# A change to a kernel

A Trainium2 kernel in Tile. Each change is traced through the code before it is run; then its result is given, and at the end why.

## The inputs

From the reference program:

~~~python
D_MODEL = 1024
BATCH = 1
SEQ = 512
DEPTH = 2
D_FF = ((8 * D_MODEL // 3 + 127) // 128) * 128
FFN_HALF = 0.5
N_SUB = 3
ML_HEADS = 4
ML_QK = D_MODEL // 2
ML_V = D_MODEL
ML_DK = ML_QK // ML_HEADS
ML_DV = ML_V // ML_HEADS
ML_CHUNK = 64
ML_IN = 2 * ML_QK + 2 * ML_V + 2 * ML_HEADS
MB_EXPAND = 2
MB_DI = MB_EXPAND * D_MODEL
MB_HEADDIM = 64
MB_HEADS = MB_DI // MB_HEADDIM
MB_GROUPS = 4
MB_HPG = MB_HEADS // MB_GROUPS
MB_STATE = 128
MB_CONV = 4
MB_CHUNK = 128
MB_CONV_DIM = MB_DI + 2 * MB_GROUPS * MB_STATE
MB_IN = 2 * MB_DI + 2 * MB_GROUPS * MB_STATE + MB_HEADS
N_MLSTM_LAYERS = (DEPTH + 1) // 2
N_MAMBA_LAYERS = DEPTH // 2
EPS = 1e-6
kernel_name = "hybrid_mlstm_mamba2_macaron_adaln"
_drawn_inputs = setup_inputs
def setup_inputs(seed: int = 0) -> dict:
    key = jax.random.key(seed)
    ks = jax.random.split(key, 24)
    D = D_MODEL
    nrm = lambda k, shape, fan_in: jax.random.normal(k, shape, jnp.float32) * (fan_in ** -0.5)
    u_dt = jax.random.uniform(ks[17], (N_MAMBA_LAYERS, MB_HEADS), jnp.float32)
    dt0 = jnp.exp(u_dt * (math.log(0.1) - math.log(1e-3)) + math.log(1e-3))
    ig_b = 0.5 * jax.random.normal(ks[12], (N_MLSTM_LAYERS, ML_HEADS), jnp.float32)
    fg_b = 3.0 + 3.0 * jax.random.uniform(ks[13], (N_MLSTM_LAYERS, ML_HEADS), jnp.float32)
    return {
        "x": jax.random.normal(ks[0], (BATCH, SEQ, D), jnp.float32),
        "c": jax.random.normal(ks[1], (BATCH, D), jnp.float32),
        "ada_w": 0.5 * nrm(ks[2], (DEPTH, D, 3 * N_SUB * D), D),
        "ada_b": 0.02 * jax.random.normal(ks[3], (DEPTH, 3 * N_SUB * D), jnp.float32),
        "norm_pre": 1.0 + 0.1 * jax.random.normal(ks[4], (DEPTH, N_SUB, D), jnp.float32),
        "norm_post": 1.0 + 0.1 * jax.random.normal(ks[5], (DEPTH, N_SUB, D), jnp.float32),
        "ffn_w1": nrm(ks[6], (DEPTH, 2, D, D_FF), D),
        "ffn_w3": nrm(ks[7], (DEPTH, 2, D, D_FF), D),
        "ffn_w2": nrm(ks[8], (DEPTH, 2, D_FF, D), D_FF),
        "ml_w_in": nrm(ks[9], (N_MLSTM_LAYERS, D, ML_IN), D),
        "ml_b_gate": jnp.concatenate([ig_b, fg_b], axis=-1),
        "ml_norm_w": 1.0 + 0.1 * jax.random.normal(ks[10], (N_MLSTM_LAYERS, ML_V), jnp.float32),
        "ml_w_out": nrm(ks[11], (N_MLSTM_LAYERS, ML_V, D), ML_V),
        "mb_w_in": nrm(ks[14], (N_MAMBA_LAYERS, D, MB_IN), D),
        "mb_conv_w": nrm(ks[15], (N_MAMBA_LAYERS, MB_CONV, MB_CONV_DIM), MB_CONV),
        "mb_conv_b": 0.02 * jax.random.normal(ks[16], (N_MAMBA_LAYERS, MB_CONV_DIM), jnp.float32),
        "mb_dt_bias": dt0 + jnp.log(-jnp.expm1(-dt0)),
        "mb_A_log": jnp.log(jax.random.uniform(ks[18], (N_MAMBA_LAYERS, MB_HEADS), jnp.float32, 1.0, 16.0)),
        "mb_D": 1.0 + 0.1 * jax.random.normal(ks[19], (N_MAMBA_LAYERS, MB_HEADS), jnp.float32),
        "mb_norm_w": 1.0 + 0.1 * jax.random.normal(ks[20], (N_MAMBA_LAYERS, MB_DI), jnp.float32),
        "mb_w_out": nrm(ks[21], (N_MAMBA_LAYERS, MB_DI, D), MB_DI),
    }
def setup_inputs(seed=0):
    import zlib
    import numpy as np
    out = dict(_drawn_inputs(seed))
    spreads = {}
    factors = {'mb_conv_b': 8.0, 'mb_D': 2.941}
    for name, (base, spread) in spreads.items():
        noise = np.random.default_rng([zlib.crc32(name.encode()), seed]).standard_normal(out[name].shape)
        drawn = base * np.exp(spread * noise) if base else spread * noise
        out[name] = __import__('jax').numpy.asarray(drawn.astype(out[name].dtype))
    for name, factor in factors.items():
        out[name] = (out[name] * factor).astype(out[name].dtype)
    return out
~~~

## The kernel

This version passes the check below. Parts that the changes do not touch are left out, as marked.

~~~python
from contextlib import ExitStack
import concourse.bass as bass
import concourse.tile as tile
from concourse import mybir
from concourse.masks import make_identity
from concourse._compat import with_exitstack
F32 = mybir.dt.float32
F32R = mybir.dt.float32r
BF16 = mybir.dt.bfloat16
AF = mybir.ActivationFunctionType
ALU = mybir.AluOpType
P = 128
T = 512
D = 1024
ND = D // P
FF = 2816
NF = FF // P
NSUB = 3
DEPTH = 2
EPS = 1e-6
BIG = 1e30
# ... lines 22 to 33 stand in the diff
    pool = lambda name, bufs=1, **k: ctx.enter_context(tc.tile_pool(name=name, bufs=bufs, **k))
# ... lines 35 to 48 stand in the diff
    tt = nc.vector.tensor_tensor
    ts = nc.vector.tensor_scalar
    stt = nc.vector.scalar_tensor_tensor
    matmul = nc.tensor.matmul
    def slot(dt=F32, name="sl"):
        return slp.tile([P, T], dt, tag="sl", name=name)
    def tmp(dt=F32, name="tmp", n=T):
        return tmpp.tile([P, n], dt, tag="tmp", name=name)
    def ps_mm():
        return mm.tile([P, T], F32, tag="mm", name="mm")
    def ps_aux():
        return aux.tile([P, T], F32, tag="aux", name="aux")
    def load_const(name):
        ap = i[name]
        t = const.tile(list(ap.shape), F32, name="c_" + name)
# ... lines 64 to 73 stand in the diff
    eps_t = const.tile([P, 1], F32, name="eps_t")
    nc.vector.memset(eps_t, EPS)
    ones = const.tile([P, P], F32, name="ones")
    nc.vector.memset(ones, 1.0)
    ones_b = const.tile([P, 1], BF16, name="ones_b")
    nc.vector.memset(ones_b, 1.0)
    ident = const.tile([P, P], F32, name="ident")
# ... lines 81 to 95 stand in the diff
        matmul(ps, stat[1], mov[0], start=False, stop=last)
    def split(dst_h, dst_l, src):
        act(dst_h, src, AF.Copy)
        tt(dst_l, src, dst_h.bitcast(F32), ALU.subtract)
    A, SH, G = {}, {}, {}
    adaq = []
    def ada_kind(l, s, kind):
        st = {}
        def step(kc):
            raw = rawp.tile([P, 1024], F32, tag="raw", name="raw")
            nc.sync.dma_start(raw, i["ada_w"][l, s * 3 + kind, kc])
            if kc == 0:
                st["acc"] = accp.tile([P, 1024], F32, tag="acc", name="acc")
                ts(st["acc"], raw, csil[:, 0:1], None, ALU.mult)
            else:
                stt(st["acc"], raw, csil[:, kc:kc + 1], st["acc"], ALU.mult, ALU.add)
            if kc == ND - 1:
                acc = st["acc"]
                parts = [tmp(BF16, "adas", 1024) for _ in range(3)]
                act(parts[0], acc, AF.Copy)
                tt(acc, acc, parts[0], ALU.subtract)
                act(parts[1], acc, AF.Copy)
                tt(parts[2], acc, parts[1], ALU.subtract)
                ps = ps_aux()
                for j in range(ND):
# ... lines 121 to 123 left out
                c0 = (l * 9 + s * 3 + kind) * ND
                n0 = (l * 3 + s) * ND
                r = const.tile([P, ND], F32, name=f"mod{l}{s}{kind}")
                tt(r, ps[:, :ND], ada_b[:, c0:c0 + ND], ALU.add)
                if kind == 0:
                    SH[l, s] = r
                elif kind == 1:
                    stt(r, r, 1.0, n_pre[:, n0:n0 + ND], ALU.add, ALU.mult)
                    A[l, s] = r
                else:
                    stt(r, r, 0.5 if s != 1 else 1.0, n_post[:, n0:n0 + ND], ALU.mult, ALU.mult)
                    G[l, s] = r
        for kc in range(ND):
            adaq.append(lambda kc=kc: step(kc))
    def pump(n):
        for _ in range(min(n, len(adaq))):
            adaq.pop(0)()
    for l in range(DEPTH):
# ... lines 142 to 147 stand in the diff
        r0 = tmp(name="r0")[:, :w]
# ... lines 149 to 238 stand in the diff
        act(e, e, AF.Exp, scale=-1.0)
        ts(acc, e, LOG1P[-1], None, ALU.mult)
        for c in LOG1P[-2::-1]:
            stt(acc, acc, c, e, ALU.add, ALU.mult)
        return acc
    def split_rows(src):
        t = slot(F32R, "rows")
        act(t[0:32], src, AF.Copy)
        tt(t[32:64], src, t[0:32].bitcast(F32), ALU.subtract)
        return t
# ... lines 249 to 276 stand in the diff
            ts(fg, fg, ml_bf, 0.0, ALU.add, ALU.min)
            tt(fg, fg, acc, ALU.subtract)
            b = slot(name="b")[0:32]
            row_ones = slot(name="row_ones")[0:32]
            nc.gpsimd.memset(row_ones, 1.0)
            nc.vector.tensor_tensor_scan(b, row_ones, fg, 0.0, ALU.mult, ALU.add)
            tt(ig, ig, b, ALU.subtract)
            m = fg
            nc.vector.tensor_tensor_scan(m, ig, ig, 0.0, ALU.max, ALU.max)
            ts(m, m, -1.0, None, ALU.mult)
            tt(b, m, b, ALU.subtract)
            self.nM = split_rows(m)
            self.nm = split_rows(b)
            ps = ps_aux()
            for c in range(4):
                nc.tensor.transpose(ps[:, c * 32:(c + 1) * 32], ig[:, c * P:(c + 1) * P], ident[0:32, 0:32])
# ... lines 293 to 310 stand in the diff
            k, q = self.k[h], self.q[h]
            pm = ps_aux()
            matmul(pm, pick(h), self.nM[0:64], start=True, stop=True)
            pd = ps_aux()
            matmul(pd, pick(h), self.nM[0:64], start=True, stop=False)
            matmul(pd, ident_r, mask_r, start=False, stop=True)
            st = []
            for c in range(4):
                t = slot(name="st")
                bias = self.aT[:, c * 32 + h:c * 32 + h + 1]
                act(t[:, c * P:(c + 1) * P], pd[:, c * P:(c + 1) * P], AF.Exp, bias=bias)
                if c < 3:
                    act(t[:, (c + 1) * P:], pm[:, (c + 1) * P:], AF.Exp, bias=bias)
                st.append(t)
            for c in range(4):
                ps = ps_aux()
                matmul(ps[:, c * P:], k[:, c * P:(c + 1) * P], q[:, c * P:], start=True, stop=True)
                tt(st[c][:, c * P:], ps[:, c * P:], st[c][:, c * P:], ALU.mult)
            den, num = ps_aux(), [ps_aux(), ps_aux()]
            for c in range(4):
                for j in range(3):
                    if j == 0:
                        lhs, dst = ones, den
                    else:
                        o = (c % 2) * 256 + (j - 1) * P
                        lhs, dst = vt[c // 2][:, o:o + P], num[j - 1]
                    matmul(dst[:, c * P:], lhs, st[c][:, c * P:], start=c == 0, stop=c == 3)
            pn = ps_aux()
            matmul(pn, pick(h), self.nm[0:64], start=True, stop=True)
            em = tmp(name="em")
            act(em, pn, AF.Exp)
            stt(em, den, -1.0, em, ALU.mult, ALU.max)
            tt(em, den, em, ALU.max)
            nc.vector.reciprocal(em, em)
            ss = None
            hs = []
            for j in range(2):
                t = slot(name="h")
                tt(t, num[j], em, ALU.mult)
                ss = sq_add(ss, t, T)
                hs.append(t)
            r = rstat(ss, T, 1.0 / 256)
# ... lines 353 to 389 stand in the diff
            acc = softplus_tail(dt, mb_dtb, 32)
            ts(dt, dt, mb_dtb, 0.0, ALU.add, ALU.max)
            tt(dt, dt, acc, ALU.add)
            row_mask = slot(name="row_mask")[0:32]
            nc.gpsimd.memset(row_mask, 1.0)
            nc.gpsimd.memset(row_mask[:, 0:T:P], 0.0)
            a = slot(name="a")[0:32]
            w = slot(name="ws")[0:32]
            ts(w, dt, mb_A, None, ALU.mult)
            nc.vector.tensor_tensor_scan(a, row_mask, w, 0.0, ALU.mult, ALU.add)
            self.ar = split_rows(a)
            al = const.tile([32, 4], F32, name="al")
            nc.vector.tensor_copy(al, a[:, P - 1:T:P])
            for c in range(4):
                act(w[:, c * P:(c + 1) * P], a[:, c * P:(c + 1) * P], AF.Exp, scale=-1.0, bias=al[:, c:c + 1])
            tt(w, w, dt, ALU.mult)
            el = const.tile([32, 4], F32, name="el")
            act(el, al, AF.Exp)
            ed = const.tile([32, P], F32, name="ed")
            for c in range(4):
                ts(ed[:, c * 32:(c + 1) * 32], ident[0:32, 0:32], el[:, c:c + 1], None, ALU.mult)
            ps = ps_aux()
            matmul(ps[:, :P], ones[0:32, :], ed, start=True, stop=True)
            for q, src in enumerate((a, dt, w)):
                for c in range(4):
                    nc.tensor.transpose(ps[:, (q + 1) * P + c * 32:(q + 1) * P + (c + 1) * 32],
                                        src[:, c * P:(c + 1) * P], ident[0:32, 0:32])
            self.cols = slot(name="cols")
# ... lines 418 to 436 stand in the diff
            for k in (2, 1, 0):
                s = 3 - k
                stt(t[:, s:], ps[:, :T - s], w(k), t[:, s:], ALU.mult, ALU.add)
            th = tmp(name="th")
# ... lines 441 to 453 stand in the diff
            for c in range(4):
                cs = slice(c * P, (c + 1) * P)
                matmul(ps[:, cs], Bf[:, cs], Cf[:, cs], start=True, stop=True)
            gs = slot(name="gs")
            act(gs, ps, AF.Copy)
            ps = ps_aux()
            for c in range(4):
                nc.tensor.transpose(ps[:, c * P:(c + 1) * P], Bf[:, c * P:(c + 1) * P], ident)
            bt = slot(name="bt")
            act(bt, ps, AF.Copy)
            v8 = lambda ap: ap.rearrange("p (h e) -> p h e", e=64)
            b8 = lambda ap: ap.unsqueeze(2).to_broadcast([P, 8, 64])
            xdt, state = [], [None]
            for c in range(4):
                ps = ps_aux()
                for j in range(4):
                    nc.tensor.transpose(ps[:, j * P:(j + 1) * P], xs[j][:, c * P:(c + 1) * P], ident)
                t = slot(name="xdt")
                tt(v8(t), v8(ps), b8(col(2, c)), ALU.mult)
                xdt.append(t)
                if c < 3:
                    w = tmp(name="xw")
                    tt(v8(w), v8(ps), b8(col(3, c)), ALU.mult)
                    ps = ps_aux()
                    matmul(ps, bt[:, c * P:(c + 1) * P], w, start=True, stop=True)
                    t = slot(name="state")
                    if c == 0:
                        act(t, ps, AF.Copy)
                    else:
                        tt(v8(t), v8(state[c]), b8(col(0, c)), ALU.mult)
                        tt(t, t, ps, ALU.add)
                    state.append(t)
# ... lines 486 to 493 stand in the diff
                    hh = 2 * j + e
                    h = g * 8 + hh
                    pa = ps_aux()
                    matmul(pa, pick(h), self.ar[0:64], start=True, stop=False)
                    matmul(pa, ident_r, mask_r, start=False, stop=True)
                    w = slot(name="w")
                    for c in range(4):
                        act(w[:, c * P:(c + 1) * P], pa[:, c * P:(c + 1) * P], AF.Exp,
                            bias=cols[:, P + c * 32 + h:P + c * 32 + h + 1])
                    tt(w, w, gs, ALU.mult)
                    for c in range(4):
                        matmul(yp[e * 64:(e + 1) * 64, c * P:(c + 1) * P], xdt[c][:, hh * 64:(hh + 1) * 64],
                               w[:, c * P:(c + 1) * P], start=True, stop=True)
                pa = ps_aux()
                matmul(pa[:, P:], pair[:, j * P:(j + 1) * P], self.ar[0:64, P:], start=True, stop=True)
                ea = tmp(name="ea")
                act(ea[:, P:], pa[:, P:], AF.Exp)
                yi = ps_aux()
                for c in range(1, 4):
# ... lines 513 to 552 stand in the diff
    ml_nw = load_const("ml_nw")
    mb_dtb = load_const("mb_dtb")
    mb_A = load_const("mb_A")
    mb_cw = load_const("mb_cw")
    mb_cb = load_const("mb_cb")
    mb_D = load_const("mb_D")
    mb_nw = load_const("mb_nw")
    for t in (ml_nw, mb_cw, mb_cb, mb_nw):
        nc.gpsimd.tensor_scalar(t, t, 0.5, None, ALU.mult)
    act(mb_A, mb_A, AF.Exp)
    nc.gpsimd.tensor_scalar(mb_A, mb_A, -1.0, None, ALU.mult)
    ident_r = const.tile([P, P], F32R, name="ident_r")
    nc.gpsimd.tensor_copy(ident_r, ident)
    mask_f = slot(name="mask_f")
    nc.gpsimd.memset(mask_f, 0.0)
    mask_v = mask_f.rearrange("p (c t) -> p c t", t=P)
    nc.gpsimd.affine_select(out=mask_v, in_=mask_v, compare_op=ALU.is_ge, fill=-BIG, base=0,
                            pattern=[[0, 4], [1, P]], channel_multiplier=-1)
    mask_r = const.tile([P, T], F32R, name="mask_r")
    nc.gpsimd.tensor_copy(mask_r, mask_f)
    sel_f = const.tile([64, 32], F32, name="sel_f")
# ... lines 574 to 660 stand in the diff
    g = {k: np.asarray(v) for k, v in inputs.items()}
    def stat(w, m=P):
        k, n = w.shape[-2:]
        w = w.reshape(w.shape[:-2] + (k // P, P, n // m, m))
# ... lines 665 to 681 stand in the diff
    gate[:, 32:36] = w[:, 3076:3080]
    r["ml_wg"] = stat(gate, 64)[0]
    r["ml_wkq"] = stat(np.concatenate([w[:, 512:1024], w[:, 0:512]], axis=1))
    r["ml_wv"] = c(stat(w[:, 1024:2048], 256).reshape(4, P, 2, 1024).transpose(0, 2, 1, 3))
    r["ml_wo"] = stat(w[:, 2048:3072])
    b = np.zeros((32, 1), np.float32)
    b[0:4, 0] = g["ml_b_gate"][0, 0:4]
    r["ml_bi"] = b
    b = np.zeros((32, 1), np.float32)
# ... lines 691 to 697 stand in the diff
    r["mb_wdt"] = stat(w[:, 5120:5152], 32)[0]
    r["mb_cw"] = c(g["mb_conv_w"][0].reshape(4, 24, P).transpose(2, 1, 0).reshape(P, 96))
    r["mb_cb"] = cols(g["mb_conv_b"][0])
    r["mb_dtb"] = c(g["mb_dt_bias"][0].reshape(32, 1))
# ... lines 702 to 709 stand in the diff
    import concourse.bacc as bacc
    from concourse.bass_utils import run_bass_kernel_spmd
    nc = bacc.Bacc("TRN2", target_bir_lowering=False, num_devices=1, dynamic_dma_scratch_size=1024)
    arrays, aps = {}, {}
# ... lines 714 to 722 stand in the diff
~~~

## The check

Each version is built for the chip and then run in the instruction-level simulator with its race detector on. The run must end, and the outputs must be finite and agree with the reference within bounds. A version can fail by a data race, a semaphore race, a deadlock, NaN or inf, wrong values, a read of memory that it has not written, or a refusal by the build. The simulator fills memory that was never written with NaN and refuses most reads of bytes that still belong to an earlier tile. Tile gives a tile its slot at its first write; tiles of one tag take their slots in the order in which the code first writes them, while other ready work may be reordered; a deadlock over slots is found when the kernel is built.

## Change 1, to the kernel above

~~~diff
--- before.py
+++ after.py
@@ -22,12 +22,13 @@
 FULL = (0, T)
 HA = (0, T // 2)
 HB = (T // 2, T)
+NT = T // P
 LOG1P = [1.0, -0.49999892711639404, 0.33329710364341736, -0.24951615929603577,
          0.1966327428817749, -0.1526966691017151, 0.10543623566627502,
          -0.05637361481785774, 0.019542528316378593, -0.0031760570127516985]
-W2_STAG = 3
-F_STAG = 5
-MLO_STAG = 4
+W2_TAIL = 5
+F_STAG = 4
+KQ_STAG = 5
 @with_exitstack
 def trunk(ctx: ExitStack, tc: tile.TileContext, i: dict, out: bass.AP):
     nc = tc.nc
@@ -35,14 +36,15 @@
     const = pool("const")
     xp = pool("xp")
     hmp = pool("hmp", 16)
-    ygp = pool("ygp", 8)
+    ygp = pool("ygp", 4)
+    growp = pool("growp", 1)
     slp = pool("slp", 44)
-    rawp = pool("rawp", 5)
+    rawp = pool("rawp", 4)
     whp = pool("whp", 3)
     wlp = pool("wlp", 3)
-    tmpp = pool("tmpp", 5)
+    tmpp = pool("tmpp", 6)
     accp = pool("accp", 1)
-    ssp = pool("ssp", 2)
+    smallp = pool("smallp", 4)
     mm = pool("mm", 4, space=bass.MemoryType.PSUM)
     aux = pool("aux", 4, space=bass.MemoryType.PSUM)
     act = nc.scalar.activation
@@ -64,10 +66,10 @@
         nc.sync.dma_start(t, ap)
         return t
     c_in = load_const("c")
-    xT = []
-    for d in range(ND):
-        t = xp.tile([P, T], F32, name=f"x{d}")
-        xT.append(t)
+    x = []
+    for t in range(NT):
+        x.append(xp.tile([P, D], F32, name=f"x{t}"))
+        nc.sync.dma_start(x[t], i["x"][t])
     ada_b = load_const("ada_b")
     n_pre = load_const("norm_pre")
     n_post = load_const("norm_post")
@@ -81,15 +83,27 @@
     make_identity(nc, ident)
     csil = const.tile([P, ND], F32, name="csil")
     act(csil, c_in, AF.Silu)
-    def unit(src, n):
+    def unit(src, n=1024, hold=False):
         raw = rawp.tile([P, 1024], F32, tag="raw", name="raw")
         nc.sync.dma_start(raw[:, :n], src)
-        hi = whp.tile([P, 1024], F32R, tag="wh", name="wh")
-        lo = wlp.tile([P, 1024], F32R, tag="wl", name="wl")
+        if hold:
+            step = T
+            his = [slot(F32R, "wh") for _ in range(-(-n // T))]
+            los = [slot(F32R, "wl") for _ in range(-(-n // T))]
+        else:
+            step = 1024
+            his = [whp.tile([P, 1024], F32R, tag="wh", name="wh")]
+            los = [wlp.tile([P, 1024], F32R, tag="wl", name="wl")]
         with tc.high_priority():
-            act(hi[:, :n], raw[:, :n], AF.Copy)
-            tt(lo[:, :n], raw[:, :n], hi[:, :n].bitcast(F32), ALU.subtract)
-        return hi, lo
+            for q, (hi, lo) in enumerate(zip(his, los)):
+                a, b = q * step, min(q * step + step, n)
+                act(hi[:, :b - a], raw[:, a:b], AF.Copy)
+                tt(lo[:, :b - a], raw[:, a:b], hi[:, :b - a].bitcast(F32), ALU.subtract)
+        def part(a, w):
+            q = a // step
+            c = slice(a - q * step, a - q * step + w)
+            return his[q][:, c], los[q][:, c]
+        return part
     def mm3(ps, stat, mov, first, last):
         matmul(ps, stat[0], mov[0], start=first, stop=False)
         matmul(ps, stat[0], mov[1], start=False, stop=False)
@@ -142,6 +156,10 @@
         for s in range(NSUB):
             for kind in (1, 0, 2):
                 ada_kind(l, s, kind)
+    def newton(out, r0, v):
+        tt(v, v, r0, ALU.mult)
+        tt(v, v, r0, ALU.mult)
+        stt(out, v, 1.5, r0, ALU.add, ALU.mult)
     def rstat(src, w, scale):
         ps = ps_aux()
         matmul(ps[:, :w], ones, src, start=True, stop=True)
@@ -149,90 +167,153 @@
         v = tmp(name="v")[:, :w]
         act(r0, ps[:, :w], AF.Abs_reciprocal_sqrt, scale=scale, bias=eps_t)
         ts(v, ps[:, :w], -0.5 * scale, -0.5 * EPS, ALU.mult, ALU.add)
-        tt(v, v, r0, ALU.mult)
-        tt(v, v, r0, ALU.mult)
-        stt(r0, v, 1.5, r0, ALU.add, ALU.mult)
+        newton(r0, r0, v)
         return r0
-    def pre(l, s, sl, hm):
-        a, b = sl
-        w = b - a
-        ss = None
-        for d in range(ND):
-            ss = sq_add(ss, xT[d][:, a:b], w)
-        r = rstat(ss, w, 1.0 / D)
-        for d in range(ND):
-            u = tmp(name="u")[:, :w]
-            stt(u, xT[d][:, a:b], A[l, s][:, d:d + 1], r, ALU.mult, ALU.mult)
-            act(hm[0][d][:, a:b], u, AF.Identity, bias=SH[l, s][:, d:d + 1])
-            stt(hm[1][d][:, a:b], u, SH[l, s][:, d:d + 1], hm[0][d][:, a:b].bitcast(F32),
-                ALU.add, ALU.subtract)
+    def rcol(mean):
+        st = smallp.tile([P, 4], F32, tag="rc", name="rc")
+        r0, v, w, r = (st[:, q:q + 1] for q in range(4))
+        act(r0, mean, AF.Abs_reciprocal_sqrt, bias=eps_t)
+        ts(v, mean, EPS, -0.5, ALU.add, ALU.mult)
+        ts(w, v, r0, r0, ALU.mult, ALU.mult)
+        ts(r, w, 1.5, r0, ALU.add, ALU.mult)
+        return r
     def sq_add(ss, src, w):
         if ss is None:
-            ss = ssp.tile([P, T], F32, tag="ss", name="ss")[:, :w]
+            ss = tmp(name="ss")[:, :w]
             act(ss, src, AF.Square)
             return ss
         q = tmp(name="sq")[:, :w]
         act(q, src, AF.Square)
         tt(ss, ss, q, ALU.add)
         return ss
+    class Pre:
+        def __init__(self, l, s):
+            self.l, self.s = l, s
+            self.hm = [[hmp.tile([P, T], F32R, tag="hm", name="hm") for _ in range(ND)] for _ in range(2)]
+            self.pt = None
+        def tok(self, t, scr):
+            st = smallp.tile([P, 2], F32, tag="st", name="st")
+            act(scr, x[t], AF.Square, accum_out=st[:, 0:1])
+            ts(st[:, 1:2], st[:, 0:1], 1.0 / D, None, ALU.mult)
+            r = rcol(st[:, 1:2])
+            act(scr, x[t], AF.Identity, scale=r)
+            if t % 2 == 0:
+                self.pt = [ps_aux() for _ in range(ND // 2)]
+            for d in range(ND):
+                o = (d % 2) * 256 + (t % 2) * P
+                nc.tensor.transpose(self.pt[d // 2][:, o:o + P], scr[:, d * P:(d + 1) * P], ident)
+            if t % 2:
+                self.half(HB if t == 3 else HA)
+        def half(self, sl):
+            a, b = sl
+            for d in range(ND):
+                src = self.pt[d // 2][:, (d % 2) * 256:(d % 2) * 256 + 256]
+                A_, S_ = A[self.l, self.s][:, d:d + 1], SH[self.l, self.s][:, d:d + 1]
+                v = tmp(name="hv")[:, :256]
+                act(v, src, AF.Identity, scale=A_, bias=S_)
+                act(self.hm[0][d][:, a:b], src, AF.Identity, scale=A_, bias=S_)
+                tt(self.hm[1][d][:, a:b], v, self.hm[0][d][:, a:b].bitcast(F32), ALU.subtract)
+    def new_yg():
+        return [ygp.tile([P, D], F32, tag="yg", name="yg") for _ in range(NT)]
     class Post:
-        def __init__(self, l, s, yg):
-            self.g, self.yg, self.ss = G[l, s], yg, {}
-        def chunk(self, d, sl, src):
-            a, b = sl
-            if sl == FULL:
-                for h in (HA, HB):
-                    self.chunk(d, h, src[:, h[0]:h[1]])
+        def __init__(self, l, s, nxt=None, yg=None):
+            self.yg = yg or new_yg()
+            self.nxt = nxt
+            self.pre = None
+            self.ssq = smallp.tile([P, 2 * NT], F32, tag="ssq", name="ssq")
+            self.grow = growp.tile([P, D], F32, tag="grow", name="grow")
+            for c in range(2):
+                ps = ps_aux()
+                for d in range(4):
+                    k = 4 * c + d
+                    matmul(ps[:, d * P:(d + 1) * P], G[l, s][:, k:k + 1].to_broadcast([P, P]), ident,
+                           start=True, stop=True)
+                act(self.grow[:, c * T:(c + 1) * T], ps, AF.Copy)
+        def evac(self, t, c, src):
+            q = tmp(name="sq")
+            cs = slice(c * T, (c + 1) * T)
+            act(q, src, AF.Square, accum_out=self.ssq[:, 2 * t + c:2 * t + c + 1])
+            tt(self.yg[t][:, cs], src, self.grow[:, cs], ALU.mult)
+        def finish(self, t):
+            m = smallp.tile([P, 1], F32, tag="m", name="m")
+            ts(m, self.ssq[:, 2 * t:2 * t + 1], self.ssq[:, 2 * t + 1:2 * t + 2], 1.0 / D, ALU.add, ALU.mult)
+            r = rcol(m)
+            stt(x[t], self.yg[t], r, x[t], ALU.mult, ALU.add)
+            if self.nxt is None:
+                nc.sync.dma_start(out[t], x[t])
                 return
-            self.ss[sl] = sq_add(self.ss.get(sl), src, b - a)
-            act(self.yg[d][:, a:b], src, AF.Identity, scale=self.g[:, d:d + 1])
-        def finish(self, sl):
-            a, b = sl
-            r = rstat(self.ss[sl], b - a, 1.0 / D)
-            for d in range(ND):
-                y = self.yg[d][:, a:b]
-                tt(y, y, r, ALU.mult)
-                tt(xT[d][:, a:b], xT[d][:, a:b], y, ALU.add)
-    def new_hm():
-        return [[hmp.tile([P, T], F32R, tag="hm", name="hm") for _ in range(ND)] for _ in range(2)]
-    def new_yg():
-        return [ygp.tile([P, T], F32, tag="yg", name="yg") for _ in range(ND)]
-    def proj(ps, src, hm, sl, m=P):
+            if self.pre is None:
+                self.pre = Pre(*self.nxt)
+            self.pre.tok(t, self.yg[t])
+    def proj(ps, wt, hm, sl, m=P):
         a, b = sl
-        hi, lo = unit(src, ND * m)
         for k in range(ND):
-            c = slice(k * m, (k + 1) * m)
-            mm3(ps[:m, a:b], (hi[:, c], lo[:, c]), (hm[0][k][:, a:b], hm[1][k][:, a:b]),
-                k == 0, k == ND - 1)
+            mm3(ps[:m, a:b], wt(k * m, m), (hm[0][k][:, a:b], hm[1][k][:, a:b]), k == 0, k == ND - 1)
+    def out_main(y, units, acts, first, last):
+        n = len(units)
+        for u, src in enumerate(units):
+            wt = unit(src)
+            for e in range(2):
+                ah, al = acts[2 * u + e]
+                for t in range(NT):
+                    c = slice(t * P, (t + 1) * P)
+                    mm3(y[t], (ah[:, c], al[:, c]), wt(e * T, T), first and u == 0 and e == 0,
+                        last and u == n - 1 and e == 1)
+    def out_tail(ys, groups, first, done):
+        held = [[unit(src, hold=True) for src in units] for units, _ in groups]
+        for t in range(NT):
+            c = slice(t * P, (t + 1) * P)
+            for (units, acts), wts, y in zip(groups, held, ys):
+                p = y[t]() if callable(y[t]) else y[t]
+                n = len(acts)
+                for k, (ah, al) in enumerate(acts):
+                    mm3(p, (ah[:, c], al[:, c]), wts[k // 2]((k % 2) * T, T), first and k == 0, k == n - 1)
+                done(t, p)
+    def out_proj(units, acts, tail, post):
+        n = len(acts) // 2
+        y = [ps_aux() for _ in range(NT)]
+        out_main(y, [units[0, u] for u in range(n)], acts, True, True)
+        for t in range(NT):
+            post.evac(t, 0, y[t])
+        y = [ps_mm() for _ in range(NT)]
+        m = n - tail
+        out_main(y, [units[1, u] for u in range(m)], acts[:2 * m], True, False)
+        def done(t, p):
+            post.evac(t, 1, p)
+            post.finish(t)
+        out_tail([y], [([units[1, u] for u in range(m, n)], acts[2 * m:])], m == 0, done)
     class Ffn:
         def __init__(self, l, h):
             self.l, self.h, self.s = l, h, 2 * h
-            self.g = {}
-        n_out = ND
-        stag_out = W2_STAG
+            self.g, self.w = {}, {}
+        def weights(self, f, hold=False):
+            self.w[f] = [unit(i["w13"][self.l, self.h, f, q], hold=hold) for q in range(2)]
         def tile_in(self, f, sl, hm):
             a, b = sl
-            p1, p3 = ps_mm(), ps_mm()
-            proj(p1, i["w13"][self.l, self.h, f, 0], hm, sl)
-            proj(p3, i["w13"][self.l, self.h, f, 1], hm, sl)
+            if f not in self.w:
+                self.weights(f)
+            p = [ps_mm(), ps_mm()]
+            for q in range(2):
+                proj(p[q], self.w[f][q], hm, sl)
             if f not in self.g:
                 self.g[f] = (slot(F32R, "gh"), slot(F32R, "gl"))
             gh, gl = self.g[f]
             s, g = tmp(name="s")[:, :b - a], tmp(name="g")[:, :b - a]
-            act(s, p1[:, a:b], AF.Silu)
-            tt(g, s, p3[:, a:b], ALU.mult)
+            act(s, p[0][:, a:b], AF.Silu)
+            tt(g, s, p[1][:, a:b], ALU.mult)
             split(gh[:, a:b], gl[:, a:b], g)
-        def tile_out(self, d, sl, post):
-            a, b = sl
-            ps = ps_mm()
-            for u in range(3):
-                f0, f1 = 8 * u, min(8 * u + 8, NF)
-                hi, lo = unit(i["w2"][self.l, self.h, d][:, f0 * P:f1 * P], (f1 - f0) * P)
-                for f in range(f0, f1):
-                    c = slice((f - f0) * P, (f - f0 + 1) * P)
-                    gh, gl = self.g[f]
-                    mm3(ps[:, a:b], (hi[:, c], lo[:, c]), (gh[:, a:b], gl[:, a:b]), f == 0, f == NF - 1)
-            post.chunk(d, sl, ps[:, a:b])
+        def first(self, hm):
+            for f in range(F_STAG):
+                self.weights(f, f > 0)
+                self.tile_in(f, HA, hm)
+            for f in range(F_STAG):
+                self.tile_in(f, HB, hm)
+        def rest(self, hm, start, rate):
+            for f in range(start, NF):
+                self.tile_in(f, FULL, hm)
+                pump(rate)
+        def outp(self, post):
+            out_proj(i["w2"][self.l, self.h], [self.g[f] for f in range(NF)], W2_TAIL, post)
     def softplus_tail(x, bias, n):
         e, acc = tmp(name="e")[:n], tmp(name="lacc")[:n]
         act(e, x, AF.Abs, bias=bias)
@@ -249,28 +330,35 @@
     def pick(h):
         return sel[:, h:h + 1].to_broadcast([64, P])
     class Mlstm:
-        l, s = 0, 1
-        n_out = ND
-        stag_out = MLO_STAG
         def __init__(self):
-            self.k, self.q, self.h = {}, {}, {}
-            self.hh, self.hl = {}, {}
+            self.k, self.q, self.og, self.w, self.h = {}, {}, {}, {}, {}
+            self.hs = [None] * ND
         def gates(self, sl, hm):
             a, b = sl
-            if sl[0] == 0:
+            if a == 0:
                 self.ig, self.fg = slot(name="ig"), slot(name="fg")
+                self.w["g"] = unit(i["ml_wg"], ND * 64)
             ps = ps_mm()
-            proj(ps, i["ml_wg"], hm, sl, 64)
+            proj(ps, self.w["g"], hm, sl, 64)
             act(self.ig[0:32, a:b], ps[0:32, a:b], AF.Identity, bias=ml_bi)
             act(self.fg[0:32, a:b], ps[32:64, a:b], AF.Copy)
-        def kq(self, j, sl, hm):
+        def kq(self, j, sl, hm, hold=False):
             a, b = sl
             dst = self.k if j < 4 else self.q
             if j % 4 not in dst:
                 dst[j % 4] = slot(name="kq")
+                self.w[j] = unit(i["ml_wkq"][j], hold=hold)
             ps = ps_mm()
-            proj(ps, i["ml_wkq"][j], hm, sl)
+            proj(ps, self.w[j], hm, sl)
             act(dst[j % 4][:, a:b], ps[:, a:b], AF.Copy, scale=P ** -0.5 if j < 4 else 1.0)
+        def first(self, hm):
+            order = (0, 4, 1, 5, 2, 6, 3, 7)
+            for sl in (HA, HB):
+                self.gates(sl, hm)
+                for n in range(KQ_STAG):
+                    self.kq(order[n], sl, hm, n > 0)
+            for j in order[KQ_STAG:]:
+                self.kq(j, FULL, hm)
         def rows(self):
             ig, fg = self.ig[0:32], self.fg[0:32]
             acc = softplus_tail(fg, ml_bf, 32)
@@ -293,18 +381,16 @@
             self.aT = const.tile([P, P], F32, name="ml_aT")
             nc.vector.tensor_copy(self.aT, ps[:, :P])
         def v(self, h, hm):
-            ws = [unit(i["ml_wv"][h, u], 1024) for u in range(2)]
+            ws = [unit(i["ml_wv"][h, u]) for u in range(2)]
             vt = [slot(name="v") for _ in range(2)]
             for u in range(2):
                 ps = ps_mm()
                 for w in range(2):
                     t0 = (2 * u + w) * P
                     for k in range(ND):
-                        c = slice((k % 4) * 256, (k % 4 + 1) * 256)
-                        wt = ws[k // 4]
                         mm3(ps[:, w * 256:(w + 1) * 256],
                             (hm[0][k][:, t0:t0 + P], hm[1][k][:, t0:t0 + P]),
-                            (wt[0][:, c], wt[1][:, c]), k == 0, k == ND - 1)
+                            ws[k // 4]((k % 4) * 256, 256), k == 0, k == ND - 1)
                 act(vt[u], ps, AF.Copy)
             return vt
         def head(self, h, vt):
@@ -353,37 +439,31 @@
             for j in range(2):
                 d = 2 * h + j
                 stt(hs[j], hs[j], ml_nw[:, d:d + 1], r, ALU.mult, ALU.mult)
-                self.h[d] = hs[j]
+            self.h[h] = hs
+        def gate(self, h):
+            for j in range(2):
+                d = 2 * h + j
+                t = self.h[h][j]
+                stt(t, self.og[d], 1.0, t, ALU.add, ALU.mult)
+                self.hs[d] = (slot(F32R, "hh"), slot(F32R, "hl"))
+                split(self.hs[d][0], self.hs[d][1], t)
         def o(self, d, hm):
             ps = ps_mm()
-            proj(ps, i["ml_wo"][d], hm, FULL)
-            th = tmp(name="th")
-            act(th, ps, AF.Tanh, scale=0.5)
-            stt(self.h[d], th, 1.0, self.h[d], ALU.add, ALU.mult)
-            self.hh[d], self.hl[d] = slot(F32R, "hh"), slot(F32R, "hl")
-            split(self.hh[d], self.hl[d], self.h[d])
-        def tile_out(self, d, sl, post):
-            a, b = sl
-            ps = ps_mm()
-            proj_sl(ps, i["ml_wout"][d], self.hh, self.hl, sl)
-            post.chunk(d, sl, ps[:, a:b])
-    def proj_sl(ps, src, xh, xl, sl):
-        a, b = sl
-        hi, lo = unit(src, 1024)
-        for k in range(ND):
-            c = slice(k * P, (k + 1) * P)
-            mm3(ps[:, a:b], (hi[:, c], lo[:, c]), (xh[k][:, a:b], xl[k][:, a:b]), k == 0, k == ND - 1)
+            proj(ps, unit(i["ml_wo"][d]), hm, FULL)
+            self.og[d] = slot(name="og")
+            act(self.og[d], ps, AF.Tanh, scale=0.5)
+        def outp(self, post):
+            out_proj(i["ml_wout"], self.hs, 4, post)
     class Mamba:
-        l, s = 1, 1
-        def __init__(self, yacc):
-            self.gz = {}
-            self.yacc = yacc
+        def __init__(self):
+            self.gz, self.w, self.bc, self.xs, self.y = {}, {}, {}, {}, {}
         def dt(self, sl, hm):
             a, b = sl
             if a == 0:
                 self.dtr = slot(name="dtr")
+                self.w["dt"] = unit(i["mb_wdt"], ND * 32)
             ps = ps_mm()
-            proj(ps, i["mb_wdt"], hm, sl, 32)
+            proj(ps, self.w["dt"], hm, sl, 32)
             act(self.dtr[0:32, a:b], ps[0:32, a:b], AF.Copy)
         def rows(self):
             dt = self.dtr[0:32]
@@ -418,19 +498,20 @@
             act(self.cols[:, 0:P], ps[:, 0:P], AF.Copy)
             act(self.cols[:, P:2 * P], ps[:, P:2 * P], AF.Copy, scale=-1.0)
             act(self.cols[:, 2 * P:], ps[:, 2 * P:], AF.Copy)
-        def z(self, g, j, sl, hm):
+        def z(self, g, j, sl, hm, hold=False):
             a, b = sl
             if a == 0:
                 self.gz[g, j] = slot(name="gz")
+                self.w["z", g, j] = unit(i["mb_wz"][g * 4 + j], hold=hold)
             ps = ps_mm()
-            proj(ps, i["mb_wz"][g * 4 + j], hm, sl)
+            proj(ps, self.w["z", g, j], hm, sl)
             th = tmp(name="th")[:, :b - a]
             act(th, ps[:, a:b], AF.Tanh, scale=0.5)
             stt(self.gz[g, j][:, a:b], th, 1.0, ps[:, a:b], ALU.add, ALU.mult)
         def conv(self, ch, hm, ps=None):
             if ps is None:
                 ps = ps_mm()
-                proj(ps, i["mb_wx"][ch], hm, FULL)
+                proj(ps, unit(i["mb_wx"][ch]), hm, FULL)
             w = lambda k: mb_cw[:, ch * 4 + k:ch * 4 + k + 1]
             t = slot(name="cv")
             act(t, ps, AF.Identity, scale=w(3), bias=mb_cb[:, ch:ch + 1])
@@ -441,13 +522,25 @@
             act(th, t, AF.Tanh)
             stt(t, th, 1.0, t, ALU.add, ALU.mult)
             return t
-        def group(self, g, hm, pre_bc=None):
-            Bf = self.conv(16 + g, hm, pre_bc and pre_bc[0])
-            Cf = self.conv(20 + g, hm, pre_bc and pre_bc[1])
-            xs = [self.conv(g * 4 + j, hm) for j in range(4)]
-            if (g, 0) not in self.gz:
+        def first(self, hm):
+            self.ps = [None, None]
+            for sl in (HA, HB):
+                a, b = sl
+                self.dt(sl, hm)
                 for j in range(4):
-                    self.z(g, j, FULL, hm)
+                    self.z(0, j, sl, hm, j > 0)
+                for q in range(2):
+                    if a == 0:
+                        self.w["bc", q] = unit(i["mb_wx"][16 + 4 * q], hold=True)
+                        self.ps[q] = ps_mm()
+                    proj(self.ps[q], self.w["bc", q], hm, sl)
+            self.bc[0] = [self.conv(16 + 4 * q, hm, self.ps[q]) for q in range(2)]
+        def bcx(self, g, hm):
+            if g > 0:
+                self.bc[g] = [self.conv(16 + 4 * q + g, hm) for q in range(2)]
+            self.xs[g] = [self.conv(g * 4 + j, hm) for j in range(4)]
+        def ssm(self, g):
+            (Bf, Cf), xs = self.bc[g], self.xs[g]
             cols = self.cols
             col = lambda q, c: cols[:, q * P + c * 32 + g * 8:q * P + c * 32 + g * 8 + 8]
             ps = ps_aux()
@@ -486,8 +579,6 @@
             pair = slot(F32R, "pair")[0:64]
             nc.vector.tensor_copy(pair.rearrange("p (h e) -> p h e", e=64),
                                   sel_f[:, g * 8:g * 8 + 8].unsqueeze(2).to_broadcast([64, 8, 64]))
-            ss = None
-            ys = []
             for j in range(4):
                 yp = ps_aux()
                 for e in range(2):
@@ -513,40 +604,47 @@
                     matmul(yi[:, c * P:(c + 1) * P], state[c][:, j * P:(j + 1) * P], Cf[:, c * P:(c + 1) * P],
                            start=True, stop=True)
                 tt(ea[:, P:], yi[:, P:], ea[:, P:], ALU.mult)
-                y = slot(name="y")
-                stt(y, xs[j], mb_D[:, g * 4 + j:g * 4 + j + 1], yp, ALU.mult, ALU.add)
+                y = xs[j]
+                stt(y, y, mb_D[:, g * 4 + j:g * 4 + j + 1], yp, ALU.mult, ALU.add)
                 tt(y[:, P:], y[:, P:], ea[:, P:], ALU.add)
-                tt(y, y, self.gz[g, j], ALU.mult)
-                ss = sq_add(ss, y, T)
-                ys.append(y)
+        def gated(self, g):
+            ss = None
+            ys = self.xs[g]
+            for j in range(4):
+                tt(ys[j], ys[j], self.gz[g, j], ALU.mult)
+                ss = sq_add(ss, ys[j], T)
             r = rstat(ss, T, 1.0 / (4 * 512))
-            self.yh, self.yl = [], []
+            self.y[g] = []
             for j in range(4):
                 stt(ys[j], ys[j], mb_nw[:, g * 4 + j:g * 4 + j + 1], r, ALU.mult, ALU.mult)
                 yh, yl = slot(F32R, "yh"), slot(F32R, "yl")
                 split(yh, yl, ys[j])
-                self.yh.append(yh)
-                self.yl.append(yl)
-        def wout(self, g, sl, post=None):
-            a, b = sl
-            for u in range(4):
-                hi, lo = unit(i["mb_wout"][g, u], 1024)
-                for e in range(2):
-                    d = 2 * u + e
-                    ps = ps_mm()
-                    for k in range(4):
-                        c = slice(e * 512 + k * P, e * 512 + (k + 1) * P)
-                        mm3(ps[:, a:b], (hi[:, c], lo[:, c]), (self.yh[k][:, a:b], self.yl[k][:, a:b]),
-                            k == 0, k == 3)
-                    y = self.yacc[d][:, a:b]
+                self.y[g].append((yh, yl))
+        def wout(self, g):
+            if g == 0:
+                self.yacc = new_yg()
+            for c in range(2):
+                y = [ps_mm() for _ in range(NT)]
+                out_main(y, [i["mb_wout"][g, c, u] for u in range(2)], self.y[g], True, True)
+                for t in range(NT):
+                    dst = self.yacc[t][:, c * T:(c + 1) * T]
                     if g == 0:
-                        act(y, ps[:, a:b], AF.Copy)
+                        act(dst, y[t], AF.Copy)
                     else:
-                        tt(y, y, ps[:, a:b], ALU.add)
-                    if post is not None:
-                        post.chunk(d, sl, y)
-    for d in range(ND):
-        nc.sync.dma_start(xT[d], i["x"][d])
+                        tt(dst, dst, y[t], ALU.add)
+        def outp(self, post):
+            g = 3
+            cnt = [0]
+            def done(t, p):
+                c = cnt[0] % 2
+                cnt[0] += 1
+                dst = self.yacc[t][:, c * T:(c + 1) * T]
+                tt(dst, dst, p, ALU.add)
+                post.evac(t, c, dst)
+                if c:
+                    post.finish(t)
+            out_tail([[ps_mm] * NT] * 2,
+                     [([i["mb_wout"][g, c, u] for u in range(2)], self.y[g]) for c in range(2)], True, done)
     pump(16)
     ml_bi = load_const("ml_bi")
     ml_bf = load_const("ml_bf")
@@ -574,87 +672,55 @@
     nc.gpsimd.tensor_tensor(sel_f, ident[0:64, 0:32], ident[0:64, 32:64], ALU.add)
     sel = const.tile([64, 32], F32R, name="sel")
     nc.gpsimd.tensor_copy(sel, sel_f)
-    hm = new_hm()
-    pre(0, 0, FULL, hm)
-    f00 = Ffn(0, 0)
-    for t in range(NF):
-        f00.tile_in(t, FULL, hm)
-        pump(3)
-    def boundary(prod, l, s, nxt):
-        post = Post(l, s, new_yg())
-        m = prod.n_out - prod.stag_out
-        for d in range(m):
-            prod.tile_out(d, FULL, post)
-        return around(post, lambda sl: [prod.tile_out(d, sl, post) for d in range(m, prod.n_out)], nxt)
-    def around(post, prod_half, nxt):
-        prod_half(HA)
-        post.finish(HA)
-        hm = None
-        if nxt is not None:
-            l, s, first = nxt
-            hm = new_hm()
-            pre(l, s, HA, hm)
-            prod_half(HB)
-            first(HA, hm)
-            post.finish(HB)
-            pre(l, s, HB, hm)
-            first(HB, hm)
-        else:
-            for d in range(ND):
-                nc.sync.dma_start(out[d][:, HA[0]:HA[1]], xT[d][:, HA[0]:HA[1]])
-            prod_half(HB)
-            post.finish(HB)
-            for d in range(ND):
-                nc.sync.dma_start(out[d][:, HB[0]:HB[1]], xT[d][:, HB[0]:HB[1]])
-        return hm
-    ml = Mlstm()
-    def ml_first(sl, hm):
-        ml.gates(sl, hm)
-        for j in (0, 4, 1, 5, 2, 6, 3, 7):
-            ml.kq(j, sl, hm)
-    hm = boundary(f00, 0, 0, (0, 1, ml_first))
+    p = Pre(0, 0)
+    yg = new_yg()
+    for t in range(NT):
+        p.tok(t, yg[t])
+    f00, f01, f10, f11 = (Ffn(l, h) for l in range(2) for h in range(2))
+    ml, mb = Mlstm(), Mamba()
+    f00.rest(p.hm, 0, 2)
+    post = Post(0, 0, (0, 1))
+    f00.outp(post)
+    hm = post.pre.hm
+    ml.first(hm)
     ml.rows()
     for h in range(4):
         vt = ml.v(h, hm)
         ml.head(h, vt)
-        pump(1)
+        pump(2)
     for d in range(ND):
         ml.o(d, hm)
         pump(1)
-    def ffn_first(f):
-        def go(sl, hm):
-            for t in range(F_STAG):
-                f.tile_in(t, sl, hm)
-        return go
-    def ffn_rest(f, hm, rate):
-        for t in range(F_STAG, NF):
-            f.tile_in(t, FULL, hm)
-            pump(rate)
-    f01 = Ffn(0, 1)
-    hm = boundary(ml, 0, 1, (0, 2, ffn_first(f01)))
-    ffn_rest(f01, hm, 3)
-    f10 = Ffn(1, 0)
-    hm = boundary(f01, 0, 2, (1, 0, ffn_first(f10)))
-    ffn_rest(f10, hm, 3)
-    mb = Mamba(None)
-    bc = {}
-    def mb_first(sl, hm):
-        a, b = sl
-        mb.dt(sl, hm)
-        for j in range(4):
-            mb.z(0, j, sl, hm)
-    hm = boundary(f10, 1, 0, (1, 1, mb_first))
-    mb.yacc = new_yg()
+    for h in range(4):
+        ml.gate(h)
+    post = Post(0, 1, (0, 2))
+    ml.outp(post)
+    f01.first(post.pre.hm)
+    f01.rest(post.pre.hm, F_STAG, 2)
+    post = Post(0, 2, (1, 0))
+    f01.outp(post)
+    f10.first(post.pre.hm)
+    f10.rest(post.pre.hm, F_STAG, 2)
+    post = Post(1, 0, (1, 1))
+    f10.outp(post)
+    hm = post.pre.hm
+    mb.first(hm)
     mb.rows()
+    mb.bcx(0, hm)
     for g in range(4):
-        mb.group(g, hm)
+        mb.ssm(g)
+        if g > 0:
+            for j in range(4):
+                mb.z(g, j, FULL, hm)
+            mb.wout(g - 1)
         if g < 3:
-            mb.wout(g, FULL)
-    f11 = Ffn(1, 1)
-    post = Post(1, 1, mb.yacc)
-    hm = around(post, lambda sl: mb.wout(3, sl, post), (1, 2, ffn_first(f11)))
-    ffn_rest(f11, hm, 3)
-    boundary(f11, 1, 2, None)
+            mb.bcx(g + 1, hm)
+        mb.gated(g)
+    post = Post(1, 1, (1, 2), mb.yacc)
+    mb.outp(post)
+    f11.first(post.pre.hm)
+    f11.rest(post.pre.hm, F_STAG, 2)
+    f11.outp(Post(1, 2))
 def _layout(inputs):
     import numpy as np
     c = lambda a: np.ascontiguousarray(a)
@@ -665,17 +731,23 @@
         x = w.ndim
         w = w.transpose(tuple(range(x - 4)) + (x - 2, x - 3, x - 4, x - 1))
         return c(w.reshape(w.shape[:-2] + (-1,)))
+    def mov(w):
+        k = w.shape[-2]
+        w = w.reshape(w.shape[:-2] + (k // 256, 2, P, 2, T))
+        x = w.ndim
+        w = w.transpose(tuple(range(x - 5)) + (x - 2, x - 5, x - 3, x - 4, x - 1))
+        return c(w.reshape(w.shape[:-2] + (-1,)))
     def cols(a):
         return c(a.reshape(-1, P).T)
     r = {}
-    r["x"] = c(g["x"][0].T.reshape(ND, P, T))
+    r["x"] = c(g["x"][0].reshape(NT, P, D))
     r["c"] = cols(g["c"][0])
     r["ada_w"] = c(g["ada_w"].reshape(DEPTH, ND, P, 9, D).transpose(0, 3, 1, 2, 4))
     r["ada_b"] = cols(g["ada_b"])
     r["norm_pre"] = cols(g["norm_pre"])
     r["norm_post"] = cols(g["norm_post"])
     r["w13"] = c(np.stack([stat(g["ffn_w1"]), stat(g["ffn_w3"])], axis=3))
-    r["w2"] = stat(g["ffn_w2"])
+    r["w2"] = mov(g["ffn_w2"])
     w = g["ml_w_in"][0]
     gate = np.zeros((D, 64), np.float32)
     gate[:, 0:4] = w[:, 3072:3076]
@@ -691,7 +763,7 @@
     b[0:4, 0] = g["ml_b_gate"][0, 4:8]
     r["ml_bf"] = b
     r["ml_nw"] = cols(g["ml_norm_w"][0])
-    r["ml_wout"] = stat(g["ml_w_out"][0])
+    r["ml_wout"] = mov(g["ml_w_out"][0])
     w = g["mb_w_in"][0]
     r["mb_wz"] = stat(w[:, 0:2048])
     r["mb_wx"] = stat(w[:, 2048:5120])
@@ -702,8 +774,7 @@
     r["mb_A"] = c(g["mb_A_log"][0].reshape(32, 1))
     r["mb_D"] = cols(np.repeat(g["mb_D"][0], 64))
     r["mb_nw"] = cols(g["mb_norm_w"][0])
-    w = stat(g["mb_w_out"][0]).reshape(4, 2, P, 4, 512)
-    r["mb_wout"] = c(w.transpose(3, 0, 2, 1, 4).reshape(4, 4, P, 1024))
+    r["mb_wout"] = mov(g["mb_w_out"][0].reshape(4, 512, D))
     return r
 def kernel(**inputs):
     import numpy as np
@@ -714,9 +785,8 @@
     for name, a in _layout(inputs).items():
         arrays[f"in_{name}"] = a
         aps[name] = nc.dram_tensor(f"in_{name}", a.shape, mybir.dt.from_np(a.dtype), kind="ExternalInput").ap()
-    out = nc.dram_tensor("out_x", (ND, P, T), F32, kind="ExternalOutput").ap()
+    out = nc.dram_tensor("out_x", (NT, P, D), F32, kind="ExternalOutput").ap()
     with tile.TileContext(nc) as tc:
         trunk(tc, aps, out)
     r = run_bass_kernel_spmd(nc, [arrays], core_ids=[0])
-    y = r.results[0]["out_x"].reshape(D, T)
-    return np.ascontiguousarray(y.T).reshape(1, T, D)
+    return np.asarray(r.results[0]["out_x"]).reshape(1, T, D)
~~~

### Trace

1. The hunks in order.
 - Constants: `NT`=4, `W2_TAIL`=5, `F_STAG`=4, `KQ_STAG`=5.
 - Pools: `ygp` 8 to 4 (now [P,1024]), `growp` 1, `rawp` 5 to 4, `tmpp` 5 to 6, `ssp` removed, `smallp` 4.
 - `x` is now token-major, four [P,1024] tiles loaded at once.
 - `unit` returns `part`; with `hold` it takes tag "sl".
 - `newton`, `rcol`; `ss` moves to "tmp".
 - `Pre`, `Post`, `out_main`, `out_tail`, `out_proj` replace `pre`, `boundary`, `around`; they use aux and mm banks.
 - Ffn, Mlstm and Mamba are split into `first`, `rest` and `outp`.
 - The driver has new pump rates, `_layout` gains `mov` and an untransposed `x`, and `kernel` an untransposed output.

2. Space. `xp` is 4×4 KiB against 8×2, equal; `ygp` is equal. `growp` +4, `rawp` −4, `tmpp` +2, `ssp` −4 KiB, and `smallp` adds under 1 KiB unless each tile is padded widely. Net growth is not positive, so no sum is needed.

3. Weight indexing. In `mov`, the reshape gives (u,e,p,c,n) and the transpose gives (c,u,p,e,n), flattened to [c,u,P,1024]. `units[0, u]` is then [P,1024], and `wt(e*T, T)` holds rows (2u+e)·128+p and columns c·512 on. `acts[2*u+e]` is the same 128 features. For `w2`, k=2816 gives 11 units; `ml_wout` gives 4; `mb_wout[g]` gives 2 with 4 acts. With `hold`, step=512, so `part(512,512)` gives q=1, columns 0:512; `part(896,128)` gives q=1, 384:512. Every request sits inside a written tile. For n=512 (`ml_wg`) and 256 (`mb_wdt`) reads end at n. The indexing agrees.

4. Does `Pre` produce the same values? `tok` squares x with `accum_out`, scales by 1/D, and `rcol` computes v=−0.5(mean+eps), w=v·r0², r=(w+1.5)·r0, a Newton step. `scr`=x·r is transposed to bank d//2, offset (d%2)·256+(t%2)·128. `half` at t=1 reads 256 columns, both tokens of d, into HA; t=3 into HB. The bias and scale are per feature, which is now the partition. hi is rounded to F32R and lo is v−hi. Two d's share a bank, but each fp32 transpose is a complete result, and as the Trainium skill's PSUM page states, clearing bits leaves data intact. The values agree.

5. Is `Post` right? `grow`: lhsT is column G broadcast, rhs is `ident`, so out[m,n]=G[n]; four d's fill 512 columns, and two c's fill 1024. `evac` squares the unscaled src into ssq[2t+c] and multiplies by grow. `finish`: (ssq0+ssq1)/D, `rcol`, x += yg·r. Each ssq column is written once per t before `finish(t)`. The multiply has one PSUM input, so the two-PSUM-input hazard does not arise. For Mamba, `yg` is `yacc`; the square reads `dst` before the in-place multiply, and Tile orders them.

6. Are A, SH, G present when used? Each kind needs 8 steps in order 1,0,2. `pump(16)` makes A, SH[0,0], just enough for `Pre(0, 0)`. `f00.rest` pumps 44: total 60, and Post(0,0,(0,1)) needs 40. Mlstm pumps 8+8: 76, and (0,2) needs 64. `f01.rest` pumps 18×2: 112, and (1,0) needs 88. `f10.rest` exhausts 144. No missing key.

7. Slot deadlock on the 44 "sl" slots. An Ffn fills all 44 with gh and gl. In `out_proj`, the second half runs `out_main` over m=11−5=6 units, whose acts 0..11 get their last read there: 24 slots free. `out_tail` holds 5 units × 4 = 20. It fits, and those reads precede the held writes without depending on them.

8. Next block: after the tail, `first` wants 2 for g[0], then 8 for the held weights of f=1. Slots occupied by the tail, 20 held plus 20 acts, leave 4. g[0] takes 2, and f=1 waits for tail t=3. All tail matmuls are earlier in code and need nothing from `first`. Peak in `first`: 3×8 held + 4×2 = 32. In `rest` held ones are already last read by HB. No cycle.

9. Mlstm. `first` holds 4×4=16, plus 2 gates and 5 kq: 23. Heads: 8 kq, 2 row tiles, 8 h, up to 4 v and 8 st, 30. After `gate`, hs is 16, og 8 and h 8 (32); held is 16 more, 48, yet og and h have had their last read in `gate`, before the held tiles in code. The wait is satisfiable. With n=4 and m=0, `out_main` gets no units; `out_tail` receives `first`=True, so accumulation still starts with start=True.

10. Mamba. `first` holds 12 for z, 8 for bc, plus dtr and 4 gz: 25. At ssm(1): ar, cols, 6 of bc/xs, y[0] 8, about 12 temporaries, 4 gz, so 32; `bcx(2)` reuses temporaries and y[0] freed by `wout(0)`. `outp`: 16 held plus 8 acts. `y = xs[j]` is overwritten only after the transposes of xs that feed xdt. gz[0] comes from `first`; gz[g] from `z` before `gated(g)`. wout covers 0..2 and `outp` g=3, each once.

11. Other tags. `wh`/`wl` (3): during `first` two tiles stay live to HB, and rest's units come later in code. tmp (6): em, ss, sq, r0, v is five at most in a head; ada takes three, released by its own matmuls. mm: Mamba's two `self.ps` banks are held, two rotate. Does HB's start=True harm HA in the same bank? HA's accumulation has ended; bits are cleared, not data. aux: c=0's four y banks are evacuated before `tok` takes four; t=2's four follow `half(HA)`. All waits point backward.

12. `growp`, `ygp` and `hmp` reuse: each Post is built after the previous outp's last evac, and the old hm is last read in `rest`/`o`/`z`/`conv`, before the next `half`. `scr=yg[t]` is rewritten only after the stt reading yg. mb's `done` alternates c by `cnt`, matching the group order for each t.

13. Operands: activation with pointer scale and bias, tensor_scalar with pointer scalars, F32R stationary [128,128] and moving 512 are all within the ScalarE and one-bank limits. The output is x[t] rows, reshaped (1,T,D), token order.

14. The riskiest new access is the held weights in the full "sl" pool; it closes on `acts[:2 * m]` releasing 24 slots against 20. No fault was found; residual risk lies in unseen builder behaviour around `accum_out` and slot scheduling. The forecast is that the version passes.

Verdict before the run: it passes the check (chance of passing: 83 in 100).

### Result

The version passed the check.

## Why change 1 passed

A near version was refused by the build:

~~~text
ValueError: Not enough space for pool "ssp" with 4 kb per partition, max_allocated=0 in MemoryType.SB. There was 1.65625 kb per partition left
  Pool allocated at kernel.py:35
  line 791, in kernel: trunk(tc, aps, out)
~~~

From that version to this one:

~~~diff
--- before.py
+++ after.py
@@ -40,10 +40,9 @@
     growp = pool("growp", 1)
     slp = pool("slp", 44)
-    rawp = pool("rawp", 5)
+    rawp = pool("rawp", 4)
     whp = pool("whp", 3)
     wlp = pool("wlp", 3)
-    tmpp = pool("tmpp", 5)
+    tmpp = pool("tmpp", 6)
     accp = pool("accp", 1)
-    ssp = pool("ssp", 2)
     smallp = pool("smallp", 4)
     mm = pool("mm", 4, space=bass.MemoryType.PSUM)
@@ -181,5 +180,5 @@
     def sq_add(ss, src, w):
         if ss is None:
-            ss = ssp.tile([P, T], F32, tag="ss", name="ss")[:, :w]
+            ss = tmp(name="ss")[:, :w]
             act(ss, src, AF.Square)
             return ss
~~~

The place nearest to breaking was SBUF space. The change adds `growp = pool("growp", 1)`, one [P,1024] fp32 tile of 4 KiB per partition, and `smallp`. The rule comes from the message: a pool is refused when its bytes exceed what is left.

The near version kept `rawp` at 5, `tmpp` at 5 and `ssp = pool("ssp", 2)`. The message names `ssp`: 4 kb wanted, 1.65625 kb left, so 2.34375 kb short, with `smallp` still to come.

The passing lines give back 4 KiB at `rawp` and drop `ssp` and its 4 KiB, while `tmpp` takes 2 KiB more. That leaves 1.65625 + 4 − 2 = 3.65625 KiB for `smallp`, whose tags `rc`, `st`, `ssq` and `m` hold 4 tiles each of at most 32 bytes of data per partition. The earlier kernel had `ssp` but no `growp`, which is how it fitted.

Dropping `ssp` moves a long-lived sum into the shared tag: `ss = tmp(name="ss")[:, :w]`. It stays live through the loop of `sq_add` calls, beside `sq`, until the matmul in `rstat` reads it; `r0` and `v` are first written after that matmul. In `head`, even counting `em`, `r0` and `v` as live with them, that is five tiles against six slots, so they would fit even if all five lived at once. Whether five `tmpp` slots would also have sufficed is not run.

The trace in hindsight. The forecast was right. Step 2 decided the space question: +4 −4 +2 −4 is −2 KiB before `smallp`, set against a kernel that already fitted, and the near version's message bears out how little room there was. Step 11 closed the move of `ss` into tag "tmp" by its count of five. Steps 7 to 10 closed the held weights in the 44 "sl" slots.

No step that the verdict rests on is false. Step 1 is loose in one clause: only `Ffn` gains a `rest`, while `Mlstm` and `Mamba` gain `first` and `outp` without it.

Step 14 left open unseen builder behaviour around `accum_out` and slot scheduling. The result settles that this version builds and that its simulated values agree, but nothing about a chip. One clause of step 11, that the three ada tiles are released by their own matmuls, rests on lines 121 to 123, which are left out; the printed code does not show those matmuls.

To carry over. When a change adds a pool to a nearly full SBUF, add up the per-partition bytes of every pool altered against the version that fitted. Where a tile moves into another tag to save a pool, count that tag's tiles live at once.
